# A change to a kernel

A Trainium2 kernel in raw Bass. Each change is traced through the code before it is run; then its result is given, and at the end why.

## The inputs

From the reference program:

~~~python
D_MODEL = 1024
BATCH = 1
SEQ = 512
DEPTH = 2
GRID_W = 64
CTX_LEN = 256
N_MIXERS = 2
NORM_EPS = 1e-6
DN_QK_HEADS = 8
DN_V_HEADS = 16
DN_HEAD_K = 128
DN_HEAD_V = 128
DN_KEY_DIM = DN_QK_HEADS * DN_HEAD_K
DN_VAL_DIM = DN_V_HEADS * DN_HEAD_V
DN_CONV_DIM = 2 * DN_KEY_DIM + DN_VAL_DIM
DN_CONV_K = 5
DN_CHUNK = 64
DN_IN_DIM = DN_CONV_DIM + DN_VAL_DIM + 4 * DN_V_HEADS
DT_MIN = 0.001
DT_MAX = 0.1
ATT_Q_HEADS = 8
ATT_KV_HEADS = 2
ATT_HEAD_DIM = 128
ATT_Q_DIM = ATT_Q_HEADS * ATT_HEAD_DIM
ATT_KV_DIM = ATT_KV_HEADS * ATT_HEAD_DIM
ATT_IN_DIM = ATT_Q_DIM + 2 * ATT_KV_DIM + ATT_Q_DIM
ATT_BLOCK = 128
ROPE_THETA = 10000.0
N_DN_LAYERS = (DEPTH + N_MIXERS - 1) // N_MIXERS
N_ATT_LAYERS = DEPTH // N_MIXERS
F32 = jnp.float32
DEPTH_2 = 1
N_MEM = 256
MAX_POS_OFFSET = 1024
BLOCK = 128
RMS_EPS = 1e-6
NEG_INF = -1e30
MLA_HEADS = 8
MLA_NOPE = 64
MLA_ROPE = 32
MLA_V = 64
MLA_QK_DIM = MLA_NOPE + MLA_ROPE
MLA_Q_RANK = 384
MLA_KV_RANK = 256
DIL_GROUPS = 3
def setup_inputs(seed=0):
    out = dict(first_inputs(seed))
    for name, value in second_inputs(seed + 1).items():
        if name != "x":
            out[name + "_2"] = value
    return out
def setup_inputs(seed=0):
    import zlib
    import numpy as np
    out = dict(_drawn_inputs(seed))
    spreads = {}
    factors = {'norm_g': 6.398,
     'dn_o_norm_g': 8.0,
     'att_q_norm_g': 8.0,
     'att_k_norm_g': 8.0,
     'mla_q_norm_2': 3.714,
     'g_mem_2': 3.301,
     'conv_b_2': 6.98}
    for name, (base, spread) in spreads.items():
        noise = np.random.default_rng([zlib.crc32(name.encode()), seed]).standard_normal(out[name].shape)
        drawn = base * np.exp(spread * noise) if base else spread * noise
        out[name] = __import__('jax').numpy.asarray(drawn.astype(out[name].dtype))
    for name, factor in factors.items():
        out[name] = (out[name] * factor).astype(out[name].dtype)
    return out
~~~

## The kernel

This version passes the check below. Parts that the changes do not touch are left out, as marked.

~~~python
import itertools
import math
from contextlib import ExitStack
import numpy as np
import concourse.bass as bass
from concourse import mybir
F32 = mybir.dt.float32
I32 = mybir.dt.int32
ALU = mybir.AluOpType
ACT = mybir.ActivationFunctionType
AX = mybir.AxisListType.X
MUL, ADD, SUB, MAX = ALU.mult, ALU.add, ALU.subtract, ALU.max
LN_SET = "natural_log_exp_and_others"
T_ALL, T_CTX, T_LAT = 768, 256, 512
# ... lines 15 to 27 left out
class Signals:
# ... lines 29 to 44 left out
    def mark(self, name, *which):
        return self.count((name, *which), self.engine + "_" + STAGE.get(name.split("_")[0], name.split("_")[0]), 1)
    def landed(self, name, *which):
        return self.count((name, *which), name, 16)
    def at(self, name, *which):
        if self.dry:
            return None, 0
        sem, value = self.events[(name, *which)]
        return self.sems[sem], value
class Issued:
    def then_inc(self, sem, by):
        return self
# ... lines 57 to 64 left out
    def wait_ge(self, sem, value):
        pass
# ... lines 67 to 69 left out
    def wait_ge(self, sem, value):
        if self.met.get(id(sem), 0) < value:
            self.met[id(sem)] = value
            self.e.wait_ge(sem, value)
# ... lines 74 to 99 left out
NCONST = 0
# ... lines 101 to 140 left out
def axial_tables():
    t = np.arange(512)
    row, col = (t // 64).astype(np.float32), (t % 64).astype(np.float32)
# ... lines 144 to 167 left out
NVEC = 0
for _name, _w in [("ada_b", 48), ("norm_g", 16), ("conv", 160), ("cvec", 16), ("final_g", 8), ("qn_g", 1),
                  ("kn_g", 1), ("pre_mix", 8), ("b_gate", 24), ("mla_q", 3), ("mla_kv", 2), ("g_mem", 8),
                  ("post_mix", 8), ("pre_ffn", 8), ("conv_b", 44), ("conv_w", 132), ("post_ffn", 8)]:
# ... lines 172 to 275 stand in the diff
            yield "scan_v", j, s, 0
            yield "scan_v", j, s, 1
            yield from also[s][:1]
            yield "scan_u", j, s, 0
            yield "scan_u", j, s, 1
# ... lines 281 to 288 stand in the diff
def lane_rows(heads, lanes):
    units = [u for h in range(heads) for u in [*(("row", h, q) for q in range(4)), ("pv", h)]]
    at, live, free, pending = 0, [], list(range(lanes)), []
# ... lines 292 to 300 left out
        for row in list(live):
# ... lines 302 to 308 left out
        while pending and not any(row is x for x in live for row in pending[0][1]):
            yield pending.pop(0)[0]
def lane_order(heads, beside=(), lanes=3):
    own, beside, done = list(lane_rows(heads, lanes)), list(beside), 0
    for i, s in enumerate(own):
        yield s
        now = len(beside) * (i + 1) // len(own)
        yield from beside[done:now]
        done = now
def gqa_order():
    beside = [("att_z", n, part) for n in range(8) for part in range(4)]
    beside[16:16] = [("att_silu", 0), *(("att_gate", h) for h in range(2))]
    own, done = list(lane_rows(8, 3)), 0
    till, gated = len(own) * 7 // 8, 2
    for i, s in enumerate(own):
        yield s
        now = min(len(beside), len(beside) * (i + 1) // till)
# ... lines 326 to 328 left out
        done = now
# ... lines 330 to 334 left out
def program(nc, D):
    ctx = ExitStack()
    with ctx:
        S = Signals(lambda name: ctx.enter_context(nc.semaphore(name)))
        at, mark, landed = S.at, S.mark, S.landed
        WORDS = 53200
        arena = ctx.enter_context(nc.sbuf_tensor("arena", [128, WORDS], F32))
        ps = ctx.enter_context(nc.psum_tensor("ps", [128, 8, 512], F32))
        psf = ps[:, :, :].rearrange("p b n -> p (b n)")
        top = [0]
        def take(n):
            a = top[0]
            top[0] += n
            assert top[0] <= WORDS, top[0]
            return arena[:, a:a + n]
        cst, vec = take(NCONST), take(NVEC)
# ... lines 351 to 353 left out
        def V(name, a=0, b=None):
            lo, hi = VECS[name]
            return vec[:, lo + a:hi if b is None else lo + b]
        ident, ones, eps = K("ident"), K("ones"), K("eps")
        SLOT = 4096
# ... lines 359 to 361 left out
        def modv(layer, c, v):
            return mod[:, layer * 48 + 2 * c + v:layer * 48 + 2 * c + v + 1]
        def gAv(layer, c, v):
            return gA[:, layer * 16 + 2 * c + v:layer * 16 + 2 * c + v + 1]
        uT = take(8 * T_ALL)
        mark_u = top[0]
# ... lines 368 to 374 stand in the diff
        qT, kT, kN = ([take(T_ALL) for _ in range(2)] for _ in range(3))
        vN, zg_ = [take(2 * T_ALL) for _ in range(2)], take(2 * T_ALL)
        lg, tmp, tm2, dtb, expa = (vN[1][:, a:a + n] for a, n in ((0, 384), (384, 192), (576, 192), (768, 32), (800, 32)))
        onorm, o_ms, nbeta, bkdec = take(128), take(12), take(192), take(192)
        Yf, PT, AT, Sst = take(6 * 512), take(6 * 512), take(6 * 512), take(512)
        rr, vn, vd, qs = (take(512) for _ in range(4))
        oF, oB = take(6 * 256), take(6 * 256)
        mark_raw = top[0]
# ... lines 383 to 390 stand in the diff
        XW = [oB[:, c * 256:c * 256 + 256] for c in range(6)]
        top[0] = mark_0
        ring.append(take(SLOT))
        hT = take(8 * T_ALL)
        mark_b = top[0]
        yT = take(16 * T_ALL)
        ada1, acc1 = [take(SLOT) for _ in range(4)], [take(1024) for _ in range(2)]
        top[0] = mark_b
# ... lines 399 to 401 left out
        top[0] = mark_c
# ... lines 403 to 407 left out
        top[0] = mark_n
# ... lines 409 to 411 left out
        top[0] = mark_b
# ... lines 413 to 420 left out
        top[0] = mark_cs
# ... lines 422 to 426 left out
        top[0] = mark_e
# ... lines 428 to 430 left out
        top[0] = mark_d
# ... lines 432 to 445 left out
        top[0] = mark_f + 3072
        Mt = [take(512) for _ in range(6)]
        top[0] = mark_l
        Mt += [take(512) for _ in range(2)]
        gs, tp = [take(512) for _ in range(2)], take(512)
        top[0] = mark_f
        LB = [take(512) for _ in range(3)]
        mx, sm5 = take(512), take(512)
        top[0] = mark_d
# ... lines 455 to 457 left out
        top[0] = mark_d
# ... lines 459 to 462 left out
        def load(name, n, used, *parts):
            LOADS.append((name, n, parts))
            USED[name, n] = used
        load("ab", 0, ("ab_pe", "in"), D["w_ab"])
        load("dn", 0, ("proj_pe", 0, 3), D["w_dn"][0])
        load("z", 0, ("z_pe", 0, 2), D["w_z"][0])
# ... lines 469 to 474 stand in the diff
        for n in range(2):
            load("att_q", n, ("att_q_pe", 4 * n + 3), D["att_in"][n])
        load("att_kv", 0, ("att_v_pe", 5), D["att_in"][2])
        for n in range(2):
            load("att_z", n, ("att_z_pe", 4 * n + 3), D["att_in"][3 + n])
# ... lines 480 to 503 left out
        def here(name, n):
            return at(f"ring{SLOT_OF[name, n]}", name, n)
        def slab(name, n):
            return ring[SLOT_OF[name, n]]
# ... lines 508 to 546 left out
        def pair(x):
# ... lines 548 to 550 left out
        SCAN = list(zip([0, 1, 2, 3, 4, 5], [1, 0, 5, 4, 3, 2]))
# ... lines 552 to 568 left out
        def branch(br):
            for n in range(8):
                yield "gate", br, n
                yield "branch", br, n
        early = [*branch(0), *branch(1)]
        MIX = list(dict.fromkeys(range(4)))
        mixture = [s for h in MIX for s in [("mix_in", h), early[4 * h], *(x for g in range(3) for x in (
            ("mix", h, g), early[4 * h + 1 + g])), ("mix_out", h)]]
# ... lines 577 to 587 stand in the diff
                name, n, parts = LOADS[i]
                s = SLOT_OF[name, n]
                if s in held:
                    e.wait_ge(*at(*USED[held[s]]))
                elif i >= TWO_SLOTS:
                    e.wait_ge(*at("fin_pe", 7))
                    e.wait_ge(*at("mu0_u", 7))
                a = 0
                for p, part in enumerate(parts):
                    last = p == len(parts) - 1
                    e.dma_start(ring[s][:, a:a + part.shape[1]], part).then_inc(
# ... lines 599 to 614 left out
            def inverses_out(j):
# ... lines 616 to 623 left out
                for q in range(8):
                    e.dma_start(Yf[q * 16:q * 16 + 16].rearrange("k (u i) -> k u i", u=24)[:, :, q * 16:q * 16 + 16],
                                D["blocks"][1, j, q].rearrange("c d (k i) -> k (c d) i", k=16)).then_inc(
                        *landed("back", j, q))
            ahead = [i for i, x in enumerate(LOADS) if x[:2] == ("z", 0)][0]
            for i in range(ahead + 1):
                fetch(i)
            for what, *which in dn_order():
# ... lines 632 to 638 stand in the diff
                    ahead += 1
                    fetch(ahead)
                elif what == "gram" and which[1] == 1:
                    blocks_out(which[0], 0, 0, 2)
                elif what == "blocks":
                    blocks_out(which[0], 1, 2, 6)
# ... lines 645 to 656 stand in the diff
            for n in range(4, 6):
                e.wait_ge(*at("mod_acc", 1, n - 4, 7, 1))
                e.dma_start(ada1[n - 4], D["ada_w"][6 + n]).then_inc(*landed(f"in_ada{n - 4}", 3))
# ... lines 660 to 666 left out
        def tensor_program(e):
            S.of("pe")
            emptied = {b: None for b in range(8)}
            def take_banks(*banks):
                for b in banks:
                    if emptied[b]:
                        e.wait_ge(*at(*emptied[b]))
            def leave_banks(event, *banks):
                for b in banks:
                    emptied[b] = event
            def mod_rows(n):
                b, w = n % 2, ada0[n]
                e.wait_ge(*at("sc"))
                e.wait_ge(*at(f"in_ada{n}", 0))
                take_banks(b)
                for k in range(8):
# ... lines 683 to 696 stand in the diff
                for c in range(4):
                    for v in range(2):
                        a = 2 * (4 * n + c) + v
                        m = e.matmul(ps[:, b, a:a + 1], acc[:, v * 512 + c * 128:v * 512 + c * 128 + 128], ones[:, 0:1],
                                     start=True, stop=True)
                m.then_inc(*mark("mod_sum", layer, n))
            def mean_square(tag, n, width, b, squares):
                take_banks(b, *([b + 1] if width > 512 else []))
                for k in range(n):
                    s = squares[k % 2]
                    e.wait_ge(*at(f"{tag}_sq", k))
                    m = e.matmul(ps[:, b, 0:min(width, 512)], ones, s[:, 0:min(width, 512)], start=k == 0, stop=k == n - 1)
                    if width > 512:
                        m = e.matmul(ps[:, b + 1, 0:width - 512], ones, s[:, 512:width], start=k == 0, stop=k == n - 1)
                    m.then_inc(*mark(f"{tag}_ms", k))
                leave_banks((f"{tag}_r", 0), b, *([b + 1] if width > 512 else []))
            def product(tag, n, w, m_tiles, x, nk, src, b, out=None, rows=128):
                out = ps[:, b, :] if out is None else out
                for k in range(nk):
                    m = e.matmul(out, w[:, (k * m_tiles + x) * 128:(k * m_tiles + x) * 128 + 128], src(k),
                                 start=k == 0, stop=k == nk - 1)
# ... lines 718 to 724 stand in the diff
            mod_turn(1)
            mod_rows(3)
            mod_turn(2)
            mod_turn(3)
            gv = gt.rearrange("p (c d h) -> p d c h", c=6, d=2)
            def ab(step):
                if step == 0:
                    w = slab("ab", 0)
                    e.wait_ge(*here("ab", 0))
# ... lines 734 to 741 left out
                elif step == 2:
# ... lines 743 to 749 left out
                    e.matmul(ps[:, 4, 0:192], ones, gt, start=True, stop=True).then_inc(*mark("ab_pe", "sums"))
                    leave_banks(("ab_gl",), 4, 5)
            def proj(j, n, part):
                wv = slab("dn", j).rearrange("p (k m) -> p k m", k=8)
                b1, b2 = PROJ[n]
                if part == 0:
                    e.wait_ge(*here("dn", j))
# ... lines 757 to 765 left out
            def norm(j, n):
# ... lines 767 to 771 left out
            def turn(j, h):
# ... lines 773 to 779 left out
            def kn(j):
# ... lines 781 to 799 left out
            def decay(j, c):
# ... lines 801 to 810 left out
            def gram(j, c):
# ... lines 812 to 913 left out
            def scan_u(j, s, d):
                b, c = 5 + 2 * d, SCAN[s][d]
                e.wait_ge(*at("scan_vd", j, s, d))
                e.wait_ge(*at("kn", j))
# ... lines 918 to 933 left out
            def finish(j):
                e.wait_ge(*at("gated", j))
                take_banks(4, 5, 6)
                for h in range(2):
                    for c in range(6):
                        n = h * 6 + c
                        m = e.transpose(ps[:, 4 + n // 4, (n % 4) * 128:(n % 4) * 128 + 128],
                                        oF[:, c * 256 + h * 128:c * 256 + h * 128 + 128], ident)
                m.then_inc(*mark("fin_pe", j))
                leave_banks(("y", j), 4, 5, 6)
            for what, *which in dn_order():
                if what == "proj":
# ... lines 946 to 956 stand in the diff
                    turn(*which)
                elif what == "kn":
                    kn(*which)
# ... lines 960 to 983 left out
            for n in range(8):
                b, w, x = 2 * (n % 2), slab("dn_out", n // 2), n % 2
                e.wait_ge(*here("dn_out", n // 2))
# ... lines 987 to 1057 left out
            for what, *which in gqa_order():
                if what == "att_z":
                    n, part = which
# ... lines 1061 to 1263 left out
            def gate(br, n):
                b, w = 4 + 2 * (n % 2), slab("gate", 2 * br + n // 4)
                x = n % 4
                e.wait_ge(*here("br", br))
                e.wait_ge(*here("gate", 2 * br + n // 4))
                take_banks(b)
                for k in range(8):
                    m = e.matmul(ps[:, b, :], w[:, k * 512 + x * 128:k * 512 + x * 128 + 128], hk(k), start=k == 0, stop=k == 7)
                m.then_inc(*mark("gate_pe", br, n))
                leave_banks(("gate_ev", br, n), b)
# ... lines 1274 to 1310 left out
            for n in range(8):
                e.wait_ge(*here("w_o", n // 4))
# ... lines 1313 to 1317 left out
            for n in range(44):
                e.wait_ge(*here("up", n // 4))
# ... lines 1320 to 1322 left out
            for n in range(8):
                e.wait_ge(*here("down", n))
# ... lines 1325 to 1327 left out
        def scalar_program(e):
            S.of("act")
            def copy(out, x, scale=None):
                if scale is None:
                    return e.activation(out, x, ACT.Copy)
                return e.activation(out, x, ACT.Copy, scale=scale)
            def mean_square(tag, n, width, b, squares, src, rstd, div, ready, free=None):
                for k in range(n):
                    e.wait_ge(*at(*ready(k)))
                    if k >= 2:
                        e.wait_ge(*at(f"{tag}_ms", k - 2))
                    e.activation(squares[k % 2][:, 0:width], src(k), ACT.Square).then_inc(*mark(f"{tag}_sq", k))
                e.wait_ge(*at(f"{tag}_ms", n - 1))
                if free:
                    e.wait_ge(*at(*free))
                e.activation(rstd[:, 0:width], psf[:, b * 512:b * 512 + width], ACT.Ln, bias=eps, scale=1.0 / div).then_inc(
                    *mark(f"{tag}_r", 0))
                e.wait_ge(*at(f"{tag}_r", 0))
                e.activation(rstd[:, 0:width], rstd[:, 0:width], ACT.Exp, scale=-0.5).then_inc(*mark(f"{tag}_r", 1))
            e.wait_ge(*at("in_vec"))
# ... lines 1348 to 1355 stand in the diff
            e.wait_ge(*at("mu0_u", 7))
            e.dma_start(dtb, D["dt_bias"].partition_broadcast(128)).then_inc(*landed("in_dtb"))
            e.dma_start(expa, D["a_log"].partition_broadcast(128)).then_inc(*landed("in_alog"))
            e.dma_start(onorm, D["o_norm_g"].partition_broadcast(128)).then_inc(*landed("in_onorm"))
            for i, size in enumerate((16, 32)):
                for n in range(3):
                    e.dma_start(joined[size][n], D["join"][i]).then_inc(*landed(f"in_joins{size}", n))
# ... lines 1363 to 1366 left out
            def ab(step):
                if step == 0:
                    e.wait_ge(*at("ab_pe", "in"))
                    copy(lg, ps[:, 4, 0:384]).then_inc(*mark("ab_lg"))
                    e.wait_ge(*at("ab_lg"))
                    e.activation(tv, lgv[:, :, 0, :], ACT.Exp, scale=-1.0).then_inc(*mark("ab_eb"))
                    e.wait_ge(*at("in_alog"))
                    e.activation(expa, expa, ACT.Exp).then_inc(*mark("ab_ea"))
                elif step == 1:
# ... lines 1376 to 1378 left out
                    e.activation(tm2, tm2, ACT.Exp, scale=-1.0).then_inc(*mark("ab_sp", 1))
                    e.wait_ge(*at("ab_sp", 1))
                    e.activation(tm2, tm2, ACT.Ln, bias=K("ones", 0, 1), scale=1.0).then_inc(*mark("ab_sp", 2))
                elif step == 3:
# ... lines 1383 to 1388 left out
                    e.activation(gl, ps[:, 4, 0:192], ACT.Exp).then_inc(*mark("ab_gl"))
            def proj(j, n):
                r = raw[n % 2]
                e.wait_ge(*at("proj_pe", j, n))
                if n >= 2:
                    e.wait_ge(*at("conv", j, n - 2))
# ... lines 1395 to 1399 left out
            def silu(j):
# ... lines 1401 to 1411 left out
            def norm(j, n):
# ... lines 1413 to 1424 left out
            def kn(j):
# ... lines 1426 to 1433 left out
            def zg(j):
# ... lines 1435 to 1437 left out
            def spread(j, c):
# ... lines 1439 to 1447 left out
            def gram(j, c):
# ... lines 1449 to 1483 left out
            def halves_w(j, c):
                e.wait_ge(*at("inv_pe", j, c, "w", 64))
                copy(XW[c][:, 128:256], ps[:, 2 + c, 0:128]).then_inc(*mark("inv_act", j, c, "w", 64))
            def scan_s(j, s, d):
# ... lines 1488 to 1492 left out
                for h in range(2):
                    m = copy(un(qs, 2 * d + h), ps[:, 5 + 2 * d, h * 128:h * 128 + 128],
                             scale=cols(eg, SCAN[s][d], d, 2 * j + h, 1))
                m.then_inc(*mark("scan_qs", j, s, d))
            def scan_v(j, s, d):
# ... lines 1498 to 1500 left out
                for h in range(2):
                    m = copy(un(vn, 2 * d + h), ps[:, 4 + 2 * d, h * 128:h * 128 + 128],
                             scale=cols(beta, SCAN[s][d], d, 2 * j + h, 1))
                m.then_inc(*mark("scan_vn", j, s, d))
            def sum_o(j):
                e.wait_ge(*at("osum", j))
                e.activation(oB, oF, ACT.Square).then_inc(*mark("osq", j))
            def sum_sq(j):
                e.wait_ge(*at("ored", j))
                e.activation(o_ms, o_ms, ACT.Ln, bias=eps, scale=1.0 / 128).then_inc(*mark("orstd", j, 0))
                e.wait_ge(*at("orstd", j, 0))
                e.activation(o_ms, o_ms, ACT.Exp, scale=-0.5).then_inc(*mark("orstd", j, 1))
            def finish(j):
                y = zg_
                e.wait_ge(*at("fin_pe", j))
                copy(y, psf[:, 2048:2048 + 1536]).then_inc(*mark("y", j))
                e.wait_ge(*at("y", j))
                e.dma_start(D["scratch"][j], y).then_inc(*landed("y_out", j))
            for what, *which in dn_order():
                if what == "proj" and which[2] == 3:
# ... lines 1521 to 1526 stand in the diff
                    norm(*which)
                elif what == "kn":
                    kn(*which)
                elif what == "z":
                    j, c, part, b = which
# ... lines 1532 to 1562 left out
            for q in range(4):
                e.dma_start(yT[:, q * 3072:(q + 1) * 3072].rearrange("p (j n) -> p j n", j=2),
                            D["scratch"][2 * q:2 * q + 2].rearrange("j p n -> p j n")).then_inc(*landed(f"in_y{q}"))
# ... lines 1566 to 1617 left out
            for what, *which in gqa_order():
                if what == "att_z":
                    n, part = which
# ... lines 1621 to 1725 left out
            def gate(br, n):
                b = 4 + 2 * (n % 2)
                e.wait_ge(*at("gate_pe", br, n))
                if br or n >= 2:
                    e.wait_ge(*at("branch_ev", *((br, n - 2) if n >= 2 else (br - 1, n + 6))))
                e.activation(gs[n % 2], ps[:, b, :], ACT.Sigmoid, bias=V("b_gate", br * 8 + n, br * 8 + n + 1)).then_inc(
                    *mark("gate_ev", br, n))
                if br < 2:
                    e.preload_act_table_set(LN_SET)
# ... lines 1735 to 1771 left out
            for n in range(8):
                e.wait_ge(*at("down_pe", n))
                copy(R[:, n * 512:(n + 1) * 512], ps[:, n % 4, :]).then_inc(*mark("down_ev", n))
            mean_square("end", 8, 512, 4, sq5, lambda k: R[:, k * 512:(k + 1) * 512], r5, 1024.0, lambda k: ("down_ev", k))
        def vector_program(e):
            S.of("dve")
            def mod_add(layer, gates, b):
                first, last = (16, 24) if gates else (0, 16)
                m = mod[:, layer * 48:layer * 48 + 48].rearrange("p (c v) -> p c v", v=2)
                e.tensor_tensor(m[:, first:last], ps[:, b, 2 * first:2 * last].rearrange("p (c v) -> p c v", v=2),
                                bc(V("ada_b", layer * 24 + first, layer * 24 + last), 2, [128, last - first, 2]), ADD).then_inc(
                    *mark("mod_m", layer, int(gates)))
                if gates:
                    return
                ga = gA[:, layer * 16:layer * 16 + 16].rearrange("p (c v) -> p c v", v=2)
                e.wait_ge(*at("mod_m", layer, 0))
                e.tensor_scalar(ga, m[:, 8:16, :], 1.0, None, ADD).then_inc(*mark("mod_g", layer, 0))
                e.wait_ge(*at("mod_g", layer, 0))
                e.tensor_tensor(ga, ga, bc(V("norm_g", layer * 8, layer * 8 + 8), 2, [128, 8, 2]), MUL).then_inc(
                    *mark("mod_g", layer, 1))
            def mod_acc(layer, n, k, w, acc):
                for v in range(2):
                    x, s = acc[:, v * 512:v * 512 + 512], scv[:, k, v:v + 1]
                    if k == 0:
                        m = e.tensor_scalar(x, w[:, 0:512], s, None, MUL)
                    else:
                        e.wait_ge(*at("mod_acc", layer, n, k - 1, v))
                        m = e.scalar_tensor_tensor(x, w[:, k * 512:(k + 1) * 512], s, x, MUL, ADD)
                    m.then_inc(*mark("mod_acc", layer, n, k, v))
# ... lines 1801 to 1805 left out
            def modulate(tag, layer, out):
                e.wait_ge(*at("mod_g", layer, 1))
                for k in range(8):
                    o = out[:, k * T_ALL:(k + 1) * T_ALL]
                    e.wait_ge(*at(f"{tag}_n", k))
                    for a, n, v in SEGS:
# ... lines 1812 to 1819 stand in the diff
            modulate("mu0", 0, uT)
            lgv = lg.rearrange("p (c a x) -> p c a x", c=6, a=2)
            tv = tmp.rearrange("p (c x) -> p c x", c=6)
            def ab(step):
                if step == 0:
                    e.wait_ge(*at("ab_eb"))
                    e.tensor_scalar(tmp, tmp, 1.0, None, ADD).then_inc(*mark("ab_d", 0))
# ... lines 1827 to 1830 left out
                    e.tensor_tensor(tv, lgv[:, :, 1, :], bc(dtb, 1, [128, 6, 32]), ADD).then_inc(*mark("ab_t"))
                elif step == 2:
                    e.wait_ge(*at("ab_sp", 2))
                    e.scalar_tensor_tensor(tmp, tmp, 0.0, tm2, MAX, ADD).then_inc(*mark("ab_d", 2))
# ... lines 1835 to 1839 left out
                elif step == 3:
                    e.wait_ge(*at("ab_gl"))
# ... lines 1842 to 1856 stand in the diff
            def norm_sq(j, n):
                x = (qT, kT)[n][j % 2]
                e.wait_ge(*at("silu", j, n))
# ... lines 1860 to 1862 left out
            def norm_x(j, n):
# ... lines 1864 to 1866 left out
            def turn(j, h):
                vv = vN[j % 2].rearrange("p (c h e) -> p c h e", c=6, h=2)
                e.wait_ge(*at("turn_pe", j, h))
                e.tensor_copy(vv[:, :, h, :], psf[:, 0:T_ALL].rearrange("p (c e) -> p c e", c=6)).then_inc(*mark("v", j, h))
            def gram(j, c):
# ... lines 1872 to 1882 left out
                e.tensor_tensor(pair(o), pair(o), bc(qk, 1, [128, 2, 2, 128]), MUL).then_inc(
# ... lines 1884 to 1954 left out
            def sum_o(j):
                e.wait_ge(*at("scan_o", j, 5))
                e.tensor_tensor(oF, oF, oB, ADD).then_inc(*mark("osum", j))
            def sum_sq(j):
                e.wait_ge(*at("osq", j))
                e.tensor_reduce(o_ms, oB.rearrange("p (c e) -> p c e", e=128), AX, ADD).then_inc(*mark("ored", j))
# ... lines 1961 to 1967 left out
            for what, *which in dn_order():
                if what == "conv":
# ... lines 1970 to 1979 stand in the diff
                    norm_x(*which)
                elif what == "turn":
                    turn(*which)
                elif what == "gram":
                    gram(*which)
# ... lines 1985 to 2001 left out
                    sum_o(*which)
                elif what == "sum_sq":
# ... lines 2004 to 2011 stand in the diff
                    e.wait_ge(*at("mod_sum", 1, n - 2))
                for k in range(8):
                    mod_acc(1, n, k, ada1[n % 4], acc1[n % 2])
            slab_sums(0)
            e.wait_ge(*at("in_h"))
            for n in range(8):
                o, b = hT[:, n * T_ALL:(n + 1) * T_ALL], 2 * (n % 2)
                e.wait_ge(*at("dn_out_pe", n))
                e.wait_ge(*at("mod_m", 0, 1))
                e.scalar_tensor_tensor(o[:, 256:768], ps[:, b, :], modv(0, 16 + n, 0), o[:, 256:768], MUL, ADD)
                e.scalar_tensor_tensor(o[:, 0:256], ps[:, b + 1, 0:256], modv(0, 16 + n, 1), o[:, 0:256], MUL, ADD).then_inc(
# ... lines 2023 to 2025 left out
                if n == 5:
                    e.wait_ge(*at("mod_sum", 1, 3))
                    mod_add(1, False, 7)
            e.wait_ge(*at("mod_sum", 1, 5))
# ... lines 2030 to 2032 left out
            def rotate(t, x):
# ... lines 2034 to 2041 left out
                e.tensor_tensor(x, x, sqb1[:, 0:512], ADD).then_inc(*mark("qk_x", t))
# ... lines 2043 to 2156 left out
            for g in range(3):
                for what, *which in lane_order(4, dilated(g + 1) if g < 2 else memory()):
# ... lines 2159 to 2169 left out
                    elif what in ("scores", "weights", "turn_p"):
# ... lines 2171 to 2173 left out
                        if g == 0:
                            bias = tab[:, h * 256 + (0 if two else 128):h * 256 + 256]
                        else:
                            bias = tab[:, 512 + g * 512 + h * 128:512 + g * 512 + h * 128 + 128]
# ... lines 2178 to 2275 left out
        def pool_program(e):
            S.of("pool")
            def zg(j):
# ... lines 2279 to 2320 left out
        def _(e):
            sync_program(Sync(e))
        @block.tensor
        def _(e):
            tensor_program(Tensor(e))
        @block.vector
        def _(e):
            vector_program(Vector(e))
        @block.scalar
        def _(e):
            scalar_program(Scalar(e))
        @block.gpsimd
        def _(e):
# ... lines 2334 to 2343 left out
def layout(a):
    D = {}
# ... lines 2346 to 2357 left out
    cw = a["dn_conv_w"][0].reshape(5, 32, 128)
    order = [t for j in range(8) for t in (j, 8 + j, 16 + 2 * j, 17 + 2 * j)]
    conv = cw[:, order, :].transpose(2, 1, 0).reshape(128, 160)
# ... lines 2361 to 2375 left out
    D["ada_w"] = np.concatenate([_tiles(a["ada_w"][i], 512) for i in range(2)])
# ... lines 2377 to 2411 left out
    D = {n: nc.dram_tensor(f"in_{n}", a.shape, mybir.dt.from_np(a.dtype), kind="ExternalInput").ap()
         for n, a in arrays.items()}
# ... lines 2414 to 2420 left out
~~~

## The check

Each version is built for the chip and then run in the instruction-level simulator with its race detector on. The run must end, and the outputs must be finite and agree with the reference within bounds. A version can fail by a data race, a semaphore race, a deadlock, NaN or inf, wrong values, a read of memory that it has not written, or a refusal by the build. The simulator fills memory that was never written with NaN and refuses most reads of bytes that still belong to an earlier tile.

## Change 1, to the kernel above

~~~diff
--- before.py
+++ after.py
@@ -172,104 +172,103 @@
     VECS[_name] = (NVEC, NVEC + _w)
     NVEC += _w
 JOINS = [(what, size) for size in (16, 32) for what in ("x", "p", "y")] + [("x", 64), ("w", 64), ("y", 64)]
+DENSE = ("proj", "z", "norm", "turn", "mod_k")
+def with_dense(slices):
+    runs = []
+    for s in slices:
+        if s[0] in DENSE or not runs:
+            runs.append([])
+        runs[-1].append(s)
+    return runs
 def dn_order():
     def project(j):
-        for n in range(4):
-            for part in range(4):
-                yield "proj", j, n, part
-                if n and part == 1:
-                    yield "conv", j, n - 1
-    def gate(j, i):
-        for c in (2 * i, 2 * i + 1):
-            for part in range(4):
-                yield "z", j, c, part, i % 2
-    def beside(j):
-        if j == 7:
-            z = itertools.chain(*(gate(7, i) for i in range(3)))
-            yield from itertools.islice(z, 12)
-            for k, s in enumerate(z):
-                yield s
-                if k < 8:
-                    yield "mod_acc", 0, 5, k
-            yield "zg", 7
-            return
-        yield from project(j + 1)
-        z = gate(j, 0)
-        yield from itertools.islice(z, 2)
-        yield "conv", j + 1, 3
-        yield from itertools.islice(z, 4)
-        yield "silu", j + 1
-        yield from z
-        yield "norm_sq", j + 1, 0
-        yield from gate(j, 1)
-        yield "norm", j + 1, 0
-        yield "norm_x", j + 1, 0
-        yield "norm_sq", j + 1, 1
-        yield "turn", j + 1, 0
-        yield from gate(j, 2)
-        yield "norm", j + 1, 1
-        yield "norm_x", j + 1, 1
-        yield "turn", j + 1, 1
-        yield "zg", j
-    def some(n, slices):
-        yield from itertools.islice(slices, n)
-    first = project(0)
-    yield from some(9, first)
+        return [("proj", j, n, part) for n in range(4) for part in range(4)]
+    def conv(j, n, first=0, last=5):
+        return [("conv", j, n, q) for q in range(first, last)]
+    def gate(j, i, banks=(0, 1)):
+        return [("z", j, c, part, banks[i % 2]) for c in (2 * i, 2 * i + 1) for part in range(4)]
+    def norms(j, n):
+        return [("norm_sq", j, n), ("norm", j, n), ("norm_x", j, n), ("turn", j, n)]
+    p = project(0)
+    yield from p[:6]
+    yield from conv(0, 0)
+    yield from p[6:8]
     yield "ab", 0
-    yield from some(5, first)
+    yield from p[8:10]
+    yield from conv(0, 1)
+    yield from p[10:12]
     yield "ab", 1
-    yield from first
+    yield from p[12:14]
+    yield from conv(0, 2)
+    yield from p[14:]
     yield "ab", 2
-    yield "conv", 0, 3
+    yield from conv(0, 3)
     yield "ab", 3
     yield "silu", 0
     for n in range(2):
-        yield "norm_sq", 0, n
-        yield "norm", 0, n
-        yield "norm_x", 0, n
-        yield "turn", 0, n
+        yield from norms(0, n)
     yield "kn", 0
+    z = iter(gate(0, 0, (4, 5)))
     for c in range(6):
         yield "spread", 0, c
         yield "decay", 0, c
+        yield next(z)
         yield "gram", 0, c
+        if c < 2:
+            yield next(z)
     for j in range(8):
-        fill = beside(j)
+        k = j + 1
+        z = [*(gate(j, 0) if j else ()), *gate(j, 1), *gate(j, 2)]
+        if j < 7:
+            p = project(k)
+            rest = [p[14], *conv(k, 2, 0, 2), p[15], *conv(k, 2, 2, 4), z[0], *conv(k, 2, 4), z[1], ("conv", k, 3, 0),
+                    z[2], ("conv", k, 3, 1), z[3], ("conv", k, 3, 2), z[4], ("conv", k, 3, 3), z[5], ("conv", k, 3, 4),
+                    ("silu", k), *z[6:8], ("norm_sq", k, 0), *z[8:12], ("norm", k, 0), ("norm_x", k, 0),
+                    ("norm_sq", k, 1), ("turn", k, 0), *z[12:16], ("norm", k, 1), ("norm_x", k, 1), ("turn", k, 1), *z[16:],
+                    ("zg", j)]
+        else:
+            p = [("mod_k", n, x) for n in (4, 5) for x in range(8)]
+            rest = [*p[14:], *z, ("zg", 7)]
         yield "clean", j
         yield "blocks", j
         if j:
             yield "sum_sq", j - 1
-        if j < 7:
-            yield from some(3, fill)
+        yield from p[:3]
         if j:
             yield "gate_o", j - 1
-        if j == 7:
-            for k in range(8):
-                yield "mod_acc", 0, 4, k
-        if j < 7:
-            yield from some(1, fill)
-        if j:
-            yield "finish", j - 1
+        yield p[3]
+        beside = {3: 4, 5: 5, 8: 6, 10: 7, 12: 8, 14: 9}
         for i in range(1, 16):
             yield "solve", j, i
-            if i % 3 == 0:
-                yield from some(1, fill)
+            if i in beside:
+                yield p[beside[i]]
+                if j < 7 and i < 14:
+                    yield "conv", k, 0, beside[i] - 4
+            if i == 7 and j:
+                yield "finish", j - 1
         yield "solved", j
-        yield from some(3, fill)
-        for step in range(len(JOINS) + 1):
-            for gang, at in ((range(3), step), (range(3, 6), step - 1)):
-                if 0 <= at < len(JOINS):
-                    for c in gang:
-                        yield (*JOINS[at], j, c)
-                    yield from some(2, fill)
-        yield from fill
+        yield p[10]
+        if j < 7:
+            yield from conv(k, 1)
+        yield from p[11:14]
+        runs, done = with_dense(rest), 0
+        steps = [(gang, at) for step in range(len(JOINS) + 1) for gang, at in ((range(3), step), (range(3, 6), step - 1))
+                 if 0 <= at < len(JOINS)]
+        for i, (gang, at) in enumerate(steps):
+            for c in gang:
+                yield (*JOINS[at], j, c)
+            now = len(runs) * (i + 1) // len(steps)
+            yield from itertools.chain(*runs[done:now])
+            done = now
         also = {s: [] for s in range(6)}
         if j < 7:
             for s, c in enumerate((0, 3, 4, 2, 5)):
-                also[s].append(("spread", j + 1, c))
-            also[0] += [("spread", j + 1, 1), ("kn", j + 1)]
+                also[s].append(("spread", k, c))
+            also[0] += [("spread", k, 1), ("kn", k)]
             for s, slices in {1: "d0 d1", 2: "g0 d3", 3: "g1", 4: "d4 d2 g3", 5: "g4 d5 g2 g5"}.items():
-                also[s] += [({"d": "decay", "g": "gram"}[x[0]], j + 1, int(x[1])) for x in slices.split()]
+                also[s] += [({"d": "decay", "g": "gram"}[x[0]], k, int(x[1])) for x in slices.split()]
+        else:
+            also[0] += [("mod_turn", 4), ("mod_turn", 5)]
         for s in range(6):
             yield "scan_s", j, s, 0
             yield "scan_s", j, s, 1
@@ -281,8 +280,6 @@
             yield "scan_o", j, s
             yield from also[s][1:]
         yield "sum_o", j
-    for n in (4, 5):
-        yield "mod_sums", 0, n
     yield "sum_sq", 7
     yield "gate_o", 7
     yield "finish", 7
@@ -368,7 +365,7 @@
         hT0 = take(8 * T_ALL)
         row = take(2048)
         scv = sc.rearrange("p (k v) -> p k v", v=2)
-        rstd0, sq0 = take(T_ALL), [take(T_ALL), take(T_ALL)]
+        rstd0, sum0, sq0 = take(T_ALL), take(T_ALL), [take(T_ALL) for _ in range(4)]
         ada0 = [take(SLOT) for _ in range(4)]
         top[0] = mark_u
         gt, beta, eg, neg_eg, kdec, gl = (take(192) for _ in range(6))
@@ -383,8 +380,7 @@
         raw = [take(774), take(774)]
         cv = [take(770) for _ in range(4)]
         sqA, rsA = take(T_ALL), take(T_ALL)
-        ada_g = arena[:, mark_raw:mark_raw + SLOT]
-        acc_g = [vN[0][:, 0:1024], arena[:, top[0] - 2 * T_ALL:top[0] - 2 * T_ALL + 1024]]
+        ada_g, row_g = arena[:, mark_raw:mark_raw + SLOT], vN[0][:, 0:1024]
         Ab, XT, tmp16 = take(768), take(768), take(450)
         joined = {size: [take(512) for _ in range(3)] for size in (16, 32)}
         XL = [rr, vn, vd, qs, Ab[:, 0:512], Sst]
@@ -469,6 +465,7 @@
         for j in range(1, 8):
             load("dn", j, ("proj_pe", j, 3), D["w_dn"][j])
             load("z", j, ("z_pe", j, 2), D["w_z"][j])
+        load("ada", 5, ("mod_pe", 5), D["ada_w"][5])
         TWO_SLOTS = len(LOADS)
         for n in range(4):
             load("dn_out", n, ("dn_out_pe", 2 * n + 1), D["dn_out"][n])
@@ -577,11 +574,12 @@
         after_mix = [*mixture, *lane_order(4, early[16:]), *branch(2)]
         def sync_program(e):
             e.dma_start(vec, D["vecs"]).then_inc(*landed("in_vec"))
-            e.dma_start(cst, D["consts"]).then_inc(*landed("in_cst"))
+            e.dma_start(ada0[0], D["ada_w"][0]).then_inc(*landed("in_ada0", 0))
             for half in range(2):
                 a, b = half * 4 * T_ALL, (half + 1) * 4 * T_ALL
                 e.dma_start(hT0[:, a:b], D["xT"][:, a:b]).then_inc(*landed(f"in_h{half}"))
-            for n in range(4):
+            e.dma_start(cst, D["consts"]).then_inc(*landed("in_cst"))
+            for n in range(1, 4):
                 e.dma_start(ada0[n], D["ada_w"][n]).then_inc(*landed(f"in_ada{n}", 0))
             held = {}
             def fetch(i):
@@ -632,7 +630,7 @@
                 if what == "turn" and which == [7, 1]:
                     e.wait_ge(*at("v", 7, 1))
                     e.dma_start(ada_g, D["ada_w"][4]).then_inc(*landed("in_ada0", 1))
-                elif what == "proj" and which[1:] == [3, 3] and which[0] < 7:
+                elif what == "proj" and which[1:] == [3, 3]:
                     ahead += 1
                     fetch(ahead)
                 elif what == "zg" and which[0] < 7:
@@ -645,12 +643,9 @@
                     blocks_in(*which)
                 elif what == "solved":
                     inverses_out(*which)
-                    if which == [7]:
-                        e.wait_ge(*at("mod_acc", 0, 4, 7, 1))
-                        e.dma_start(ada_g, D["ada_w"][5]).then_inc(*landed("in_ada1", 1))
             for i in range(TWO_SLOTS, TWO_SLOTS + 3):
                 fetch(i)
-            e.wait_ge(*at("fin_pe", 7))
+            e.wait_ge(*at("in_y3"))
             for n in range(4):
                 e.dma_start(ada1[n], D["ada_w"][6 + n]).then_inc(*landed(f"in_ada{n}", 2))
             fetch(TWO_SLOTS + 3)
@@ -683,14 +678,28 @@
                     m = e.matmul(ps[0:2, b, :], scv[:, k, :], w[:, k * 512:(k + 1) * 512], start=k == 0, stop=k == 7)
                 m.then_inc(*mark("mod_pe", n))
                 leave_banks(("mod_row", n), b)
+            def mod_k(n, k):
+                b, w = n - 4, ada_g if n == 4 else slab("ada", 5)
+                if k == 0:
+                    if n == 4:
+                        e.wait_ge(*at("in_ada0", 1))
+                    else:
+                        e.wait_ge(*here("ada", 5))
+                    take_banks(b)
+                m = e.matmul(ps[0:2, b, :], scv[:, k, :], w[:, k * 512:(k + 1) * 512], start=k == 0, stop=k == 7)
+                if k == 7:
+                    m.then_inc(*mark("mod_pe", n))
+                    leave_banks(("mod_row", n), b)
             def mod_turn(n):
                 e.wait_ge(*at("mod_row", n))
-                take_banks(2)
-                for c in range(4 * n, 4 * n + 4):
-                    m = e.transpose(ps[:, 2, 2 * c:2 * c + 2], row[0:2, c * 128:(c + 1) * 128], ident[0:2, 0:2])
+                b, x = (2, row[:, n * 512:(n + 1) * 512]) if n < 4 else (3, row_g[:, (n - 4) * 512:(n - 3) * 512])
+                take_banks(b)
+                for c in range(4):
+                    a = 2 * (4 * n + c)
+                    m = e.transpose(ps[:, b, a:a + 2], x[0:2, c * 128:(c + 1) * 128], ident[0:2, 0:2])
                 m.then_inc(*mark("mod_tr", n))
-                if n == 3:
-                    leave_banks(("mod_m", 0, 0), 2)
+                if n % 2:
+                    leave_banks(("mod_m", 0, n // 4), b)
             def mod_sums(layer, n, b, acc):
                 e.wait_ge(*at("mod_acc", layer, n, 7, 1))
                 take_banks(b)
@@ -718,7 +727,12 @@
                 m.then_inc(*mark(f"{tag}_pe", n))
                 leave_banks((f"{tag}_ev", n), b)
             mod_rows(0)
-            mean_square("mu0", 8, T_ALL, 3, sq0)
+            e.wait_ge(*at("in_cst"))
+            e.wait_ge(*at("mu0_add", 7))
+            take_banks(3, 4)
+            e.matmul(ps[:, 3, :], ones, sum0[:, 0:512], start=True, stop=True)
+            e.matmul(ps[:, 4, 0:256], ones, sum0[:, 512:768], start=True, stop=True).then_inc(*mark("mu0_ms"))
+            leave_banks(("mu0_r", 0), 3, 4)
             mod_rows(1)
             mod_turn(0)
             mod_rows(2)
@@ -946,11 +960,10 @@
                     proj(*which)
                 elif what == "ab":
                     ab(*which)
-                elif what == "mod_sums":
-                    layer, n = which
-                    mod_sums(layer, n, 7, acc_g[n - 4])
-                    if n == 5:
-                        leave_banks(("mod_m", 0, 1), 7)
+                elif what == "mod_k":
+                    mod_k(*which)
+                elif what == "mod_turn":
+                    mod_turn(*which)
                 elif what == "norm":
                     norm(*which)
                 elif what == "turn":
@@ -1348,8 +1361,15 @@
             e.activation(sc, V("cvec"), ACT.Silu).then_inc(*mark("sc"))
             e.preload_act_table_set(LN_SET)
             e.wait_ge(*at("in_cst"))
-            mean_square("mu0", 8, T_ALL, 3, sq0, lambda k: hT0[:, k * T_ALL:(k + 1) * T_ALL], rstd0, 1024.0,
-                        lambda k: (f"in_h{k // 4}",))
+            for k in range(8):
+                e.wait_ge(*at(f"in_h{k // 4}"))
+                if k >= 4:
+                    e.wait_ge(*at("mu0_add", max(k - 4, 1)))
+                e.activation(sq0[k % 4], hT0[:, k * T_ALL:(k + 1) * T_ALL], ACT.Square).then_inc(*mark("mu0_sq", k))
+            e.wait_ge(*at("mu0_ms"))
+            e.activation(rstd0, psf[:, 1536:1536 + T_ALL], ACT.Ln, bias=eps, scale=1.0 / 1024.0).then_inc(*mark("mu0_r", 0))
+            e.wait_ge(*at("mu0_r", 0))
+            e.activation(rstd0, rstd0, ACT.Exp, scale=-0.5).then_inc(*mark("mu0_r", 1))
             for n in range(4):
                 e.wait_ge(*at("mod_pe", n))
                 copy(row[0:2, n * 512:(n + 1) * 512], ps[0:2, n % 2, :]).then_inc(*mark("mod_row", n))
@@ -1521,6 +1541,11 @@
                     proj(which[0], which[1])
                 elif what == "ab":
                     ab(*which)
+                elif what == "mod_k":
+                    n, k = which
+                    if k == 7:
+                        e.wait_ge(*at("mod_pe", n))
+                        copy(row_g[0:2, (n - 4) * 512:(n - 3) * 512], ps[0:2, n - 4, :]).then_inc(*mark("mod_row", n))
                 elif what == "silu":
                     silu(*which)
                 elif what == "norm":
@@ -1812,8 +1837,12 @@
                         m = e.tensor_scalar(o[:, a:a + n], o[:, a:a + n], gAv(layer, k, v), modv(layer, k, v), MUL, ADD)
                     m.then_inc(*mark(f"{tag}_u", k))
             e.wait_ge(*at("in_vec"))
-            for half in range(2):
-                e.wait_ge(*at(f"in_h{half}"))
+            for k in range(1, 8):
+                e.wait_ge(*at("mu0_sq", k))
+                x = sq0[0] if k == 1 else sum0
+                if k > 1:
+                    e.wait_ge(*at("mu0_add", k - 1))
+                e.tensor_tensor(sum0, x, sq0[k % 4], ADD).then_inc(*mark("mu0_add", k))
             normalise("mu0", hT0, uT, rstd0)
             e.wait_ge(*at("mod_tr", 3))
             mod_add(0, False, 2)
@@ -1842,15 +1871,15 @@
                     e.tensor_scalar(nbeta, beta, -1.0, None, MUL)
                     e.tensor_tensor(bkdec, beta, kdec, MUL)
                     e.tensor_scalar(neg_eg, eg, -1.0, None, MUL).then_inc(*mark("ab_neg"))
-            def conv(j, n):
-                cw = V("conv", 5 * (4 * j + n), 5 * (4 * j + n) + 5)
-                r = raw[n % 2]
-                e.wait_ge(*at("raw", j, n))
-                e.wait_ge(*at("pads"))
-                if j:
-                    e.wait_ge(*at("v", j - 1, 1))
-                e.tensor_scalar(cv[n], r[:, 0:770], cw[:, 0:1], None, MUL).then_inc(*mark("tap", j, n, 0))
-                for q in range(1, 5):
+            def conv(j, n, q):
+                cw, r = V("conv", 5 * (4 * j + n), 5 * (4 * j + n) + 5), raw[n % 2]
+                if q == 0:
+                    e.wait_ge(*at("raw", j, n))
+                    e.wait_ge(*at("pads"))
+                    if j:
+                        e.wait_ge(*at("v", j - 1, 1))
+                    e.tensor_scalar(cv[n], r[:, 0:770], cw[:, 0:1], None, MUL).then_inc(*mark("tap", j, n, 0))
+                else:
                     e.wait_ge(*at("tap", j, n, q - 1))
                     e.scalar_tensor_tensor(cv[n], r[:, q:q + 770], cw[:, q:q + 1], cv[n], MUL, ADD).then_inc(
                         *(mark("tap", j, n, q) if q < 4 else mark("conv", j, n)))
@@ -1970,10 +1999,9 @@
                     conv(*which)
                 elif what == "ab":
                     ab(*which)
-                elif what == "mod_acc":
-                    layer, n, k = which
-                    e.wait_ge(*at(f"in_ada{n - 4}", 1))
-                    mod_acc(layer, n, k, ada_g, acc_g[n - 4])
+                elif what == "mod_turn" and which == [5]:
+                    e.wait_ge(*at("mod_tr", 5))
+                    mod_add(0, True, 3)
                 elif what == "norm_sq":
                     norm_sq(*which)
                 elif what == "norm_x":
@@ -2004,8 +2032,6 @@
                     sum_sq(*which)
                 elif what == "gate_o":
                     gate_o(*which)
-            e.wait_ge(*at("mod_sum", 0, 5))
-            mod_add(0, True, 7)
             def slab_sums(n):
                 e.wait_ge(*at(f"in_ada{n % 4}", 2 + n // 4))
                 if n >= 2:
~~~

### Trace

1. Inventory, in diff order.
- `dn_order` is rewritten. `conv` becomes five slices, `z` lists are cut by index into `rest`, gate (0,0) moves to bank 4 beside `gram`, `mod_acc` becomes `mod_k`, and `mod_turn` enters scan 7.
- Startup memory: `sum0` and four `sq0` buffers. `acc_g` is replaced by `row_g = vN[0][:, 0:1024]`.
- `LOADS` gains `("ada", 5)`; the direct load of slab 5 goes.
- Sync: the startup DMAs are reordered, `proj` (7,3,3) now fetches, and the ada1 loads wait on `in_y3`.
- PE: `mod_k` in banks 0 and 1, `mod_turn` in bank 2 or 3, and one ones-matmul pair in banks 3 and 4 for mu0.
- ACT: squares rotate over four buffers; the `mod_row` copies for n = 4, 5 are added.
- DVE: the `mu0_add` chain, `conv` by q, and `mod_add(0, True, 3)`.

2. Startup squares. ACT writes `sq0[k % 4]`. At k=4 it waits for `mu0_add` 1, which read sq0[0] and sq0[1]. At k=5 it waits for add 1, at k=6 for add 2, at k=7 for add 3; each is the reader of the reused buffer. DVE k=1 waits for `mu0_sq` 1 (ACT is in order, so sq 0 is covered), and k=2..7 wait for the previous add. PE waits for add 7 and `in_cst`. ACT then reads words 1536..2303, banks 3 and 4, after `mu0_ms`. This closes. The removed DVE `in_h` waits are implied: sq 7 follows `in_h1`.

3. `ada_g` spans 4096 words from `mark_raw`, over raw (1548 words) and most of cv (3080). Its load still waits for `("v", 7, 1)`, and no conv for k=8 is emitted (`if j < 7 and i < 14`). PE waits for `in_ada0` 1 before slice 0, so slab 4 is written before it is read.

4. Does `row_g` hit live vN[0]? Head pair 6 uses vN[0]. The copy waits for `mod_pe` 4, behind all scan 6 PE work in program order, and that work waited for `scan_vd`. The printed lines cover it. `mod_turn` writes columns 2*(4n+c), so 32..47 for n = 4, 5, and `mod_add` reads 2*16..2*24, the same ones. It waits for `mod_tr` 5. Bank 3 is taken through `take_banks`.

5. Fetch count for the ring. The old order had 7 proj plus 7 zg fetches; the new one has 8 plus 7, one for the one added load. `proj` (7,3,3) brings z 7 and `zg` 6 brings ada 5. `mod_k` (5,0) waits on `here("ada", 5)`. Balanced.

6. Conv slices: i = 3, 5, 8, 10, 12 give q = 0..4 of conv(k,0), after p[3]. conv(k,1) comes after p[10]; p[7] is its part 3. In `rest`, q = 0, 1 and 2, 3 of conv 2 follow p[14] and p[15], then q 4. All five taps are present, in order, each waiting for the previous `tap`.

7. Now the z lists. For j = 0, `z = [*gate(0, 1), *gate(0, 2)]`, 16 slices. z[0:8] is gate 1 (c = 2, 3) in bank 1. z[8:12] is c = 4, parts 0..3, with `banks[2 % 2]` = bank 0. Then `rest` puts `("norm", k, 0)`, `("norm_x", k, 0)`, `("norm_sq", k, 1)`, `("turn", k, 0)`, and only then z[12:16], which is c = 5 in bank 0. The old order emitted each gate whole before a norm or turn. `with_dense` only groups; it keeps the order.

8. Is bank 0 live between c = 4 and c = 5? The PE body of z is left out. The ring entry `load("z", j, ("z_pe", j, 2), ...)` names index 2 as the last use of the slab, while c runs to 5. The event is therefore per pair of c, and a pair of 256-column outputs fills one 512-word bank. The result of c = 4 must wait in bank 0 until c = 5 is finished.

9. What does turn(1, 0) write? DVE copies `psf[:, 0:T_ALL]` after `turn_pe`, so PE has filled words 0..767: all of bank 0 and words 0..255 of bank 1. It does so after c = 4 has been written and before any copy of it. Whichever half holds c = 4, bank 0 is covered completely. Both writes are on PE and land in issue order, so the gate values of c = 4 are gone.

10. Could `take_banks` in turn protect them? `emptied[0]` is set by `leave_banks` when an event is named. If z names it only at the end of the pair, turn waits for an older event and overwrites. If z named it earlier, the wait would be for a copy that needs c = 5 later on PE, a deadlock. Neither keeps c = 4 intact.

11. After turn(1, 0), PE goes on to z[12], c = 5, in bank 0. DVE is then reading words 0..767 for `v` (1, 0). A pair that took its bank at c = 4 has no reason to take it again at c = 5; in that case nothing orders this write after the DVE copy. The Trainium skill's PSUM page says that a TensorE write and a VectorE read of one bank and quadrant at once is a collision, and that separate engines need a semaphore. Here even bytes overlap, since half of bank 0 is written while the whole of it is read. If z does take its bank at each c, the write waits for `v` and only the lost values of step 9 remain. That line is left out.

12. Middle trip, j = 3: z has 24 slices, z[8:12] is c = 2 in bank 1, turn(4, 0) covers words 0..255 of bank 1, and z[12:16] is c = 3 in bank 1. The same split occurs for every j from 1 to 6. For j = 7 there is no norm or turn, and `[*p[14:], *z]` keeps each gate whole after slab 5 ends in bank 1.

13. Gate (0,0) in bank 4 beside `gram`: gram also runs beside scan, which holds banks 4 to 7, so no overlap is suggested; its own lines are left out.

14. Weighing. The broken pair is certain from the order and the turn's extent. Its first visible effect should be the unordered PE write of c = 5 against the DVE copy of `turn`, a data race on bank 0 at j = 0. Wrong values are the next candidate if the hidden z code takes its bank again; a deadlock is less likely.

Verdict before the run: it fails with a data race (chance of passing: 9 in 100).

### Result

The version deadlocked.

~~~text
DeadlockException: Deadlock detected!
simulate(): machine quiescent with 46 timeline(s) still parked — deadlock:
  core 0 I-14080: parked on SemWait { wait: SyncWait { sync_type: semaphore, id: 132, ant_name: Some("dve_mod"), wait_mode: sem_ge_imm, wait_value: Some(26), wait_reg: None }, receive_overhead_ns: 4 }
  core 0 I-17552: parked on SemWait { wait: SyncWait { sync_type: semaphore, id: 132, ant_name: Some("dve_mod"), wait_mode: sem_ge_imm, wait_value: Some(26), wait_reg: None }, receive_overhead_ns: 35 }
[cut]
~~~

## Trying a fix

Both printed lines wait for `dve_mod` 26. Counted from the code, 26 is likely `mu0_u` 7: seven `mu0_add`, eight `mu0_n`, three from `mod_add`, eight `mu0_u`. Which engines those two lines belong to is cut. DVE cannot reach that count: `mod_add(0, False, 2)` waits for `mod_tr` 3. On PE, `if n % 2` lets `mod_turn(1)` call `leave_banks(("mod_m", 0, 0), 2)`, so `mod_turn(2)` in `take_banks(2)` waits for `mod_m` (0, 0), which DVE emits only after `mod_tr` 3, behind that wait. The release must come after turns 3 and 5 alone, where the old `n == 3` stood. The deadlock also hides the split gate of steps 7 to 9: z[12:16] must precede `turn`. No other printed release repeats the early one.

~~~diff
--- before.py
+++ after.py
@@ -224,6 +224,6 @@
             rest = [p[14], *conv(k, 2, 0, 2), p[15], *conv(k, 2, 2, 4), z[0], *conv(k, 2, 4), z[1], ("conv", k, 3, 0),
                     z[2], ("conv", k, 3, 1), z[3], ("conv", k, 3, 2), z[4], ("conv", k, 3, 3), z[5], ("conv", k, 3, 4),
-                    ("silu", k), *z[6:8], ("norm_sq", k, 0), *z[8:12], ("norm", k, 0), ("norm_x", k, 0),
-                    ("norm_sq", k, 1), ("turn", k, 0), *z[12:16], ("norm", k, 1), ("norm_x", k, 1), ("turn", k, 1), *z[16:],
+                    ("silu", k), *z[6:8], ("norm_sq", k, 0), *z[8:16], ("norm", k, 0), ("norm_x", k, 0),
+                    ("norm_sq", k, 1), ("turn", k, 0), ("norm", k, 1), ("norm_x", k, 1), ("turn", k, 1), *z[16:],
                     ("zg", j)]
         else:
@@ -699,5 +699,5 @@
                     m = e.transpose(ps[:, b, a:a + 2], x[0:2, c * 128:(c + 1) * 128], ident[0:2, 0:2])
                 m.then_inc(*mark("mod_tr", n))
-                if n % 2:
+                if n in (3, 5):
                     leave_banks(("mod_m", 0, n // 4), b)
             def mod_sums(layer, n, b, acc):
~~~

Turns 0 to 3 now fill bank 2 without a wait between them, `mod_tr` 3 releases `mod_add`, and turn 5 still leaves bank 3 to `mod_m` (0, 1). Each gate pair is whole before `turn` takes banks 0 and 1, as in the passing order. No slice count changes. The remaining risk is in code that the deadlock kept from running: left-out bank choices beside gate (0,0), the ring slots with one more load, and `row_g`. Chance of passing: 77 in 100.

The patched version passed the check.

The run confirms the patches together; on a chip the patched version was not run. The second hunk cures the cycle. The first, never tested alone, rests on a guess at the left-out z body and gives up dense work between `turn` and the second `norm`. "z[12:16] must precede" is too strong: delaying z[8:12] would also keep the gate whole. "without a wait between them" is false: each turn has `e.wait_ge(*at("mod_row", n))`. "Each gate pair is whole before `turn`" holds only in part: for j = 1 to 6 gate 2, `*z[16:]`, is whole but follows both turns, while the passing order had it between them.

## Why change 1 failed

The rule that decides the case comes from the code: a wait must not need an increment that depends on the waiter's own later work. Before the change `if n == 3:` protected these lines, since bank 2 was given away only after its last turn.

A chip would hang too: the Trainium skill's page on debugging hangs names unsatisfiable semaphore waits as a cause. Not run there.

The trace in hindsight. Step 4 is where it went wrong, by omission. It checked `mod_turn` only for n = 4 and 5 and closed with "Bank 3 is taken through `take_banks`". The shared lines were not traced for n = 0 to 3, although `if n == 3:` had become `if n % 2:`. Running n = 1 and then n = 2 by hand, beside `e.wait_ge(*at("mod_tr", 3))`, shows the cycle.

Step 10 treated deadlock only for the `z` banks. Step 14 called the broken pair certain; startup stalls before `dn_order` runs on PE, so that fault could not be met first.

The split of steps 7 to 12 is correctly counted in the slices: `*z[8:12]` and `*z[12:16]` straddle `("turn", k, 0)`. Steps 8 to 11 inferred its effect from the unprinted z body, so a race or lost values remain likely, not shown: no run had the split without the deadlock. The patched version removes it with `*z[8:16]`.

To carry over. When a condition that records a bank's release event is widened for new cases, run it for every old value too, and check that the next `take_banks` of that bank does not wait for an event which needs the waiter's own later work.
